# A change to a kernel

A Trainium2 kernel in raw Bass. Each change is traced through the code before it is run; then its result is given, and at the end why.

## The inputs

From the reference program:

~~~python
D_MODEL = 2048
BATCH = 1
SEQ = 256
DEPTH = 1
GDN_HEADS = 8
GDN_HEAD_DIM = 128
GDN_WIDTH = GDN_HEADS * GDN_HEAD_DIM
GDN_CONV = 4
GDN_CHUNK = 64
MOBA_HEADS = 8
MOBA_HEAD_DIM = 128
MOBA_WIDTH = MOBA_HEADS * MOBA_HEAD_DIM
MOBA_BLOCK = 256
MOBA_TOPK = 3
MOBA_QBLOCK = 64
ROPE_THETA = 500000.0
ROPE_DIM = MOBA_HEAD_DIM // 4
D_FF = 5632
FFN_CONV = 3
NORM_EPS = 1e-6
NEG_INF = -1e30
IN_SPLITS = (3 * GDN_WIDTH, GDN_HEADS, GDN_HEADS, GDN_WIDTH, 3 * MOBA_WIDTH, D_MODEL, D_MODEL)
IN_DIM = sum(IN_SPLITS)
MIX_WIDTH = D_MODEL
POOL_WIDTH = MIX_WIDTH // 2
RWKV_WIDTH = MIX_WIDTH - POOL_WIDTH
POOL_WINDOWS = (2, 4, 8, 16)
N_POOL_GROUPS = len(POOL_WINDOWS)
POOL_GROUP = POOL_WIDTH // N_POOL_GROUPS
HEAD_SIZE = 64
N_RWKV_HEADS = RWKV_WIDTH // HEAD_SIZE
D_DECAY_LORA = 64
D_AAA_LORA = 64
D_MV_LORA = 32
D_GATE_LORA = 160
D_FF_2 = 4 * D_MODEL
D_PLE = 256
GN_EPS = 64e-5
SHIFT_WIDTH = 3 * RWKV_WIDTH + D_DECAY_LORA + D_AAA_LORA + D_GATE_LORA
def setup_inputs(seed=0):
    out = dict(first_inputs(seed))
    for name, value in second_inputs(seed + 1).items():
        if name != "x":
            out[name + "_2"] = value
    return out
def setup_inputs(seed=0):
    import zlib
    import numpy as np
    out = dict(_drawn_inputs(seed))
    spreads = {}
    factors = {'ln1': 3.78,
     'gdn_norm': 6.972,
     'ln2': 3.351,
     'ffn_conv_bias': 6.657,
     'attn_norm_2': 3.914,
     'k_k_2': 59.2,
     'k_a_2': 3.153,
     'gn_g_2': 60.472,
     'gn_b_2': 63.992,
     'mlp_norm_2': 12.21,
     'ple_norm_2': 200.0,
     'final_norm_2': 21.348,
     'pool_scale_2': 3.318,
     'p_2': 8.0,
     'w_ple_gate_2': 8.0,
     'w_ple_proj_2': 8.0}
    for name, (base, spread) in spreads.items():
        noise = np.random.default_rng([zlib.crc32(name.encode()), seed]).standard_normal(out[name].shape)
        drawn = base * np.exp(spread * noise) if base else spread * noise
        out[name] = jnp.asarray(drawn.astype(out[name].dtype))
    for name, factor in factors.items():
        out[name] = (out[name] * factor).astype(out[name].dtype)
    return out
~~~

## The kernel

This version passes the check below. Parts that the changes do not touch are left out, as marked.

~~~python
import math
from contextlib import ExitStack
import numpy as np
import concourse.bass as bass
from concourse import mybir
F = mybir.dt.float32
FR = mybir.dt.float32r
I32 = mybir.dt.int32
ALU = mybir.AluOpType
ACT = mybir.ActivationFunctionType
AX = mybir.AxisListType
T = 256
D = 2048
# ... lines 14 to 34 left out
def constants():
# ... lines 36 to 54 left out
        same = (i[:, None] // (2 * b)) == (i[None, :] // (2 * b))
# ... lines 56 to 68 left out
    osel = np.zeros((128, 32))
    osel[:, 0:2] = 1.0
    put("osel", osel)
    hsel = np.zeros((128, 128))
# ... lines 73 to 84 left out
class Queue:
# ... lines 86 to 92 left out
    def wait(self, *tokens):
        for tok in tokens:
            if tok is None:
                continue
            sem, v = tok
            if self.seen.get(id(sem), 0) < v:
                self.seen[id(sem)] = v
                self.ops.append((sem, v))
                self.t = max(self.t, Queue.when(tok) + HOP)
    def do(self, fn, *tokens, chain=True, sig=True, cost=0.3):
        self.wait(*tokens)
        if chain:
            self.wait((self.sem, self.n) if self.n else None)
        self.ops.append((fn, self.sem if sig else None))
        self.t += cost
        if sig:
            return self.mark()
        return None
# ... lines 111 to 114 left out
    def dma(self, fn, sem, *tokens):
        self.wait(*tokens)
# ... lines 117 to 141 left out
NR = 3
NS = 4
def build(nc, io):
    with ExitStack() as ctx:
# ... lines 146 to 152 left out
        raw = sb("raw", [128, NR, 1024])
        shi = sb("shi", [128, NS, 1024], FR)
        slo = sb("slo", [128, NS, 1024], FR)
        at = nc.sbuf_base
# ... lines 157 to 163 left out
        AR = 21804
        rb = sb("rb", [128, T])[:, :]
        ar = sb("ar", [128, AR])
        psm = ctx.enter_context(nc.psum_tensor("psm", [128, 2, 1024], F))
        psb = ctx.enter_context(nc.psum_tensor("psb", [128, 4, 512], F))
        PE, V, A, P, SP = [Queue(sem(n), tail) for n, tail in
                           (("s_pe", PE_TAIL), ("s_v", 0.0), ("s_a", 0.0), ("s_p", 0.0), ("s_sp", 0.0))]
        s_raw = [sem(f"s_raw{i}") for i in range(NR)]
# ... lines 172 to 175 left out
        def C(name, a=0, n=None):
            s, k = CON[name]
            return con[:, s + a:s + a + (k - a if n is None else n)]
# ... lines 179 to 194 left out
        def gplan(key, w, row0, col0, ncols, nk, kc=2):
            tiles = [(w, row0 + 128 * k, kc, col0, ncols) for k in range(0, nk, kc)]
            plan.append((key, tiles))
        for g in range(6):
            gplan("moba", w_in, 0, 4112 + 512 * g, 512, 16)
        gplan("bd", w_in, 0, 3072, 16, 16, kc=16)
# ... lines 201 to 240 left out
            gplan("pg", io["w_ple_gate_2"][0], 0, 512 * g, 512, 16)
        tiles = [t for _, ts in plan for t in ts]
        def issue(j):
            w, r, kc, c, n = tiles[j]
            dst = raw[:, j % NR, 0:kc * n].rearrange("p (k n) -> p k n", k=kc)
            src = w[r:r + 128 * kc, c:c + n].rearrange("(k p) n -> p k n", p=128)
            SP.dma(lambda e: e.dma_start(dst, src), s_raw[j % NR], lo_tok.get(j - NR))
            begin = max(Queue.when(lo_tok.get(j - NR)) + 1.4, dma_free[0])
# ... lines 249 to 264 stand in the diff
        banks = [Bank(psb[:, i, :]) for i in range(4)]
        nb = [0]
        def bank():
            idle = [b for b in banks if not b.busy]
            b = min(idle, key=lambda b: max([Queue.when(t) for t in b.free], default=0.0))
            b.busy = True
            return b
        bgs = [[], [], []]
# ... lines 273 to 277 left out
        def bg_step(w):
            th = bgs[w]
            try:
                toks = next(th[0])
            except StopIteration:
                th.pop(0)
# ... lines 284 to 287 left out
        def bg_ready(until=0.0):
            asked = set()
            while True:
                lanes = [w for w in LANES if bgs[w] and w not in asked and due[w] <= max(PE.t, until)]
# ... lines 292 to 297 left out
        def fg_step():
            while fgs:
# ... lines 300 to 304 left out
        def fg_drain():
            while fgs:
                fg_step()
        def bg_until(done):
            while not done():
                lanes = [w for w in LANES if bgs[w]]
# ... lines 311 to 314 left out
        def bg_drain():
            bg_until(lambda: not any(bgs))
        def mm3(out, wh, wl, ah, al, nat, start, stop):
            ops = ((wh, ah), (wh, al), (wl, ah)) if not nat else ((ah, wh), (ah, wl), (al, wh))
            for i, (l, r) in enumerate(ops):
                PE.do(lambda e, l=l, r=r, st=(start and i == 0), sp=(stop and i == 2):
                      e.matmul(out, l, r, start=st, stop=sp, skip_group_check=True),
                      sig=False, chain=False, cost=0.0134 + 0.4167e-3 * r.shape[-1])
        def group(key, act, epi, needs=(), nat=False, fg=1):
            gkey, ts = plan[cur[0]]
            assert gkey == key, (gkey, key)
            cur[0] += 1
            nb[0] += 1
            slot = slots[nb[0] % 2]
            PE.wait(*needs)
            nk = sum(t[2] for t in ts)
# ... lines 331 to 338 stand in the diff
                sh = shi[:, j % NS, 0:kc * n].rearrange("p (k n) -> p k n", k=kc)
                sl = slo[:, j % NS, 0:kc * n].rearrange("p (k n) -> p k n", k=kc)
                for q in range(kc):
                    ah, al = act(k)
                    first, last = k == 0, k == nk - 1
                    if nat:
                        for t in range(2):
                            mm3(slot.ap[:, 512 * t:512 * t + n], sh[:, q, :], sl[:, q, :],
                                ah[:, 128 * t:128 * t + 128], al[:, 128 * t:128 * t + 128], True, first, last)
                    else:
                        for f in range((n + 127) // 128):
                            m = min(128, n - 128 * f)
                            mm3(slot.ap[0:m, 256 * f:256 * f + 256], sh[:, q, 128 * f:128 * f + m],
                                sl[:, q, 128 * f:128 * f + m], ah, al, False, first and f % 2 == 0, last)
                            if q < kc - 1 or f < (n + 127) // 128 - 1:
                                bg_ready()
                    k += 1
                fn, _ = PE.ops[-1]
# ... lines 357 to 364 stand in the diff
        def mms(lst, *tokens):
            PE.wait(*tokens)
            for i, (o, l, r, st, sp) in enumerate(lst):
                tok = PE.do(lambda e, o=o, l=l, r=r, st=st, sp=sp:
                            e.matmul(o, l, r, start=st, stop=sp, skip_group_check=True),
                            sig=(i == len(lst) - 1), chain=False,
                            cost=2 * max(0.112, 0.005 + 0.8334e-3 * columns(r)))
            return tok
        def trs(lst, *tokens):
            PE.wait(*tokens)
            for i, (o, a) in enumerate(lst):
                tok = PE.do(lambda e, o=o, a=a: e.transpose(o, a, C("ident")),
                            sig=(i == len(lst) - 1), chain=False, cost=0.112)
            return tok
        table = [None]
        def acost(ap, fn=ACT.Copy):
            own = {ACT.Sqrt: 1, ACT.Sin: 2, ACT.Ln: 3, ACT.Exp: 0, ACT.Tanh: 0}.get(fn, table[0])
# ... lines 382 to 386 left out
        def act(out, in_, fn, *tokens, scale=1.0, **kw):
            return A.do(lambda e: e.activation(out, in_, fn, scale=scale, **kw), *tokens, cost=acost(out, fn))
        def tt(out, a, b, op, *tokens, q=None):
            return (q or V).do(lambda e: e.tensor_tensor(out, a, b, op), *tokens, cost=vcost(out, q))
        def ts(out, a, s1, s2, o1, o2, *tokens, q=None):
            if o2 is None:
                return (q or V).do(lambda e: e.tensor_scalar(out, a, s1, None, o1), *tokens, cost=vcost(out, q))
            return (q or V).do(lambda e: e.tensor_scalar(out, a, s1, s2, o1, o2), *tokens, cost=vcost(out, q))
        def stt(out, a, s, b, o1, o2, *tokens):
            return V.do(lambda e: e.scalar_tensor_tensor(out, a, s, b, o1, o2), *tokens, cost=vcost(out))
        def rec(o, *tokens):
            return V.do(lambda e: e.reciprocal(o, o), *tokens, cost=0.16 + 6.3e-3 * columns(o))
        def hilo(h, l, src, *tokens, scale=1.0):
            ta = A.do(lambda e: e.activation(h, src, ACT.Copy, scale=scale), *tokens, cost=acost(h))
            if scale == 1.0:
                return V.do(lambda e: e.tensor_tensor(l, src, h.bitcast(F), ALU.subtract), ta, *tokens,
                            cost=vcost(l))
            return V.do(lambda e: e.scalar_tensor_tensor(l, src, scale, h.bitcast(F), ALU.mult, ALU.subtract),
                        ta, *tokens, cost=vcost(l))
# ... lines 406 to 408 left out
        for f in range(4):
            t_x.append(load(x[:, 4 * f:4 * f + 4, :], io["xt"][:, 4 * f:4 * f + 4, :]))
            if f < NR:
                issue(f)
        t_con = load(con[:, :], io["consts"])
        class Norm:
            def __init__(self, wname, ready, first=None, place=None, into=None):
                self.w, self.first, self.n, self.ready = wname, first, 0, ready
                self.h, self.l = into or (gh, gl)
                top = ar[:, AR - 3072:AR]
# ... lines 419 to 422 left out
                self.sq = self.sqs[0]
                self.toks, self.tp, self.rb = {}, [None, None], None
            def split(self, f, tok):
                for k in range(4 * f, 4 * f + 4):
                    ta = act(self.h[:, k, :], x[:, k, :], ACT.Copy, tok, *self.ready, scale=W(self.w, k, 1))
                for k in range(4 * f, 4 * f + 4):
                    self.toks[f] = stt(self.l[:, k, :], x[:, k, :], W(self.w, k, 1), self.h[:, k, :].bitcast(F),
                                       ALU.mult, ALU.subtract, ta)
            def squares(self, f, tok):
                for i in range(2 if self.first else 1):
# ... lines 433 to 435 left out
                    if i == 0:
                        ta = act(o, x[:, 4 * f:4 * f + 4, :].rearrange("p a b -> p (a b)"), ACT.Square, tok,
                                 self.tp[0], *self.ready)
                    else:
                        for k in range(4 * f, 4 * f + 4):
                            ta = act(o[:, 256 * (k % 4):256 * (k % 4) + 256], x[:, k, :], ACT.Square, tok,
                                     self.tp[1], scale=W(self.first, k, 1))
# ... lines 443 to 447 left out
            def part(self, f, tok):
                def first():
                    self.split(f, tok)
                    yield
                fgs.insert(0, first())
                fgs.append(self.squares(f, tok))
                if f == 3:
                    bgs[2].append(self.finish())
            def finish(self):
                while self.n < 4:
                    yield
                yield [t for t in self.tp if t]
                b = bank()
                n = 2 if self.first else 1
# ... lines 462 to 478 stand in the diff
                    self.r1 = r1
                b.free = (tv,)
                self.rb = tv
                yield ()
        hn = [None]
        def act_h(k):
            PE.wait(hn[0].toks[k // 4])
            return hn[0].h[:, k, :], hn[0].l[:, k, :]
        def need_rb():
            while hn[0].rb is None:
# ... lines 489 to 492 left out
        def in_rms(dst, ps, tp, *tokens):
            need_rb()
            return tt(dst, ps.rearrange("p (a b) -> p a b", a=4), bc(rb, 4), ALU.mult, tp, *tokens)
        class Al:
            def __init__(self, at=0):
                self.at = at
            def __call__(self, n, *shape):
                a = ar[:, self.at:self.at + n]
# ... lines 501 to 521 left out
        class Inv:
# ... lines 523 to 531 left out
            def run(self, mt, t_mt, inv_free, flat):
# ... lines 533 to 535 left out
                b = bank()
                m4 = b.ap.rearrange("p (m t n) -> p m t n", m=2, t=2)
                tp = trs([(m4[:, m // 2, m % 2, :], mt[:, m, :]) for m in range(4)], t_mt, *b.free)
                for t in range(2):
                    tt(SR[:, 1 - t, 1, :, :], mp[:, :, t, :], bc(C("nm0t"), 2), ALU.mult, t_mt, *inv_free, q=P)
                for t in range(2):
                    tq = tt(SR[:, t, 1, :, :], SR[:, t, 1, :, :], bc(C("ident"), 2), ALU.add, q=P)
                tt(L, mp[:, :, 0, :], m4[:, :, 1, :], ALU.add, tp, *inv_free)
                for t in range(2):
                    tv = tt(SR[:, t, 0, :, :], m4[:, :, t, :], bc(C("nm0"), 2), ALU.mult)
                b.free = (tv,)
                for t in range(2):
                    t_X = tt(SR[:, t, 0, :, :], SR[:, t, 0, :, :], bc(C("ident"), 2), ALU.add)
# ... lines 549 to 551 left out
                t_R = act(like(flat, 2), self.view(1, 2), ACT.Copy, t_X, tq)
                yield (t_X, tq)
                for l in range(6):
                    s = 2 << l
                    b = bank()
                    tp = mms([(like(b.ap[:, 128 * m:128 * m + 128], s), L[:, m, :], self.view(0, s, m), m == 0, True)
                              for m in range(2)], t_X, tq, *b.free)
                    tv = tt(Y, b.ap[:, 0:256].rearrange("p (a b) -> p a b", a=2), bc(C("lv", 128 * l, 128), 2),
# ... lines 560 to 562 left out
                    b, b2 = bank(), bank()
                    tp = mms([(b.ap[:, 128 * m:128 * m + 128], R[:, m, :], Y[:, m, :], m == 0, True)
                              for m in range(2)], tv, t_R, *b.free)
                    tp2 = mms([(b2.ap[:, 128 * m:128 * m + 128], Y[:, m, :], R[:, m, :], m == 0, True)
# ... lines 567 to 575 left out
                    if l < 5:
                        t_R = act(like(flat, 2 * s), self.view(1, 2 * s), ACT.Copy, toks[1])
                    yield (t_X,) if l < 5 else toks[1:]
                self.tok = toks[1]
        V.wait(t_par)
        A.wait(t_par)
        al = Al()
        gq, gk, gv = al(2048, 8), al(2048, 8), al(2048, 8)
        mbase = al.at
        mq, mk, mv = al(2048, 8), al(2048, 8), al(2048, 2)
        tbase = al.at
        al2 = Al(mbase)
        sz, mg = al2(2048, 8), al2(4096, 16)
        bd = al(32, 2)
        ls = al(160)
        wbase = al.at
# ... lines 592 to 599 stand in the diff
                yield from nm.squares(f, t_x[f])
            yield (t_con,)
            for q in (PE, V, A, P):
                q.wait(t_con)
            yield from nm.finish()
        bgs[2].append(first_norm())
        al = Al(wbase)
        rope_c, rope_s = al(256), al(256)
# ... lines 608 to 614 left out
        def sincos(out, quarter):
            V.do(lambda e: e.tensor_scalar(tmpa, ang, 1.0 / TWO_PI, quarter, ALU.mult, ALU.add))
            V.do(lambda e: e.tensor_scalar(tmpa, tmpa, MAGIC, None, ALU.add))
            V.do(lambda e: e.tensor_scalar(tmpa, tmpa, -MAGIC, None, ALU.add))
            V.do(lambda e: e.scalar_tensor_tensor(out, tmpa, -P1, ang, ALU.mult, ALU.add))
            V.do(lambda e: e.scalar_tensor_tensor(out, tmpa, -P2, out, ALU.mult, ALU.add))
            V.do(lambda e: e.scalar_tensor_tensor(out, tmpa, -P3, out, ALU.mult, ALU.add))
            V.do(lambda e: e.tensor_scalar(out, out, quarter * TWO_PI, 3.1415925, ALU.add, ALU.min))
            tv = V.do(lambda e: e.tensor_scalar(out, out, -3.1415925, None, ALU.max))
            return act(out, out, ACT.Sin, tv)
        tt_ = {}
        def tables():
            tt_["conv"] = ts(W("conv"), W("conv"), 0.5, None, ALU.mult, None)
            V.do(lambda e: e.tensor_copy(ang, posi.bitcast(I32)), t_pos)
            V.do(lambda e: e.tensor_scalar(ang, ang, C("invf"), None, ALU.mult))
# ... lines 630 to 632 left out
            yield (nm.rb,)
            b = bank()
            tp = trs([(b.ap[:, 128 * t:128 * t + 128], rb[:, 128 * t:128 * t + 128]) for t in range(2)],
                     nm.rb, *b.free)
            src = b.ap[:, 0:256].rearrange("p (a b) -> p a b", a=2)[:, :, 0]
            tt_["rbn"] = b_t = V.do(lambda e: e.tensor_copy(rbn, src), tp)
            b.free = (b_t,)
            yield ()
        bgs[2].append(tables())
# ... lines 642 to 649 left out
        def epi_v(g):
            def epi(ps, tp):
                bg_until(lambda: "rbn" in tt_)
                for t in range(2):
                    tok = act(mv[:, t, 512 * g:512 * g + 512], ps[:, 512 * t:512 * t + 512], ACT.Copy, tp, tt_["rbn"],
                              scale=rbn[:, t:t + 1])
# ... lines 656 to 658 left out
        hl_f, hh_f = lf[:, 0:2048], hf[:, 0:2048]
        mt0 = al.at
        mtmp = Al(mt0)
        bdr = ar[:, mt0 + 2192:mt0 + 2448]
# ... lines 663 to 667 left out
        def rope():
            while "rope" not in tt_:
                yield
            yield (tt_["rope"],)
            for buf, toks in ((mq, tq_), (mk, tk_)):
                for hp in range(4):
                    v2 = buf[:, 2 * hp:2 * hp + 2, :]
                    b = bank()
                    b2 = b.ap.rearrange("p (a b) -> p a b", a=2)
                    tp = mms([(b2, C("perm"), v2, True, True)], toks[hp // 2], *b.free)
                    tpl = tt(t1, v2, bc(rope_c, 2), ALU.mult, toks[hp // 2], tt_["rope"], q=P)
                    tv = tt(t2, b2, bc(rope_s, 2), ALU.mult, tp, tt_["rope"])
                    b.free = (tv,)
                    tv = tt(v2, t1, t2, ALU.add, tpl, tp)
                    P.wait(tv)
# ... lines 683 to 689 stand in the diff
            t_of = tro[-1]
            P.wait(tro[-1])
            A.wait(tro[-1])
            yield (tro[-1],)
            for h in range(w, 8, 2):
                b = bank()
                tp = mms([(b.ap[:, 0:128], mq[:, h, 0:128], mk[:, h, 0:128], True, True),
                          (b.ap[:, 128:384], mq[:, h, 128:256], mk[:, h, :], False, True)], tro[-1], *b.free)
                def ends(ap):
                    return ap[:, 0:512].rearrange("p (a b) -> p a b", a=2)[:, :, 0:128]
                tv = tt(ends(sm), ends(b.ap), bc(C("cm"), 2), ALU.add, tp)
                ta = act(sm[:, 128:256], b.ap[:, 128:256], ACT.Copy, tv)
                b.free = (ta,)
                yield (ta,)
                V.wait(ta)
                V.do(lambda e: e.tensor_reduce(st[:, 0:1], sm[:, 0:128], AX.X, ALU.max))
                V.do(lambda e: e.tensor_reduce(st[:, 1:2], sm[:, 128:384], AX.X, ALU.max), cost=0.45)
                tv = ts(st[:, 2:4], st[:, 0:2], -scale, None, ALU.mult, None)
                A.do(lambda e: e.activation(sm[:, 0:128], sm[:, 0:128], ACT.Exp, scale=scale, bias=st[:, 2:3],
                                            accum_out=st[:, 4:5]), tv)
                ta = A.do(lambda e: e.activation(sm[:, 128:384], sm[:, 128:384], ACT.Exp, scale=scale,
                                                 bias=st[:, 3:4], accum_out=st[:, 5:6]), tv, cost=0.6)
                yield (ta,)
                V.do(lambda e: e.reciprocal(st[:, 6:8], st[:, 4:6]), ta)
                ts(sm[:, 0:128], sm[:, 0:128], st[:, 6:7], None, ALU.mult, None)
                tv = ts(sm[:, 128:384], sm[:, 128:384], st[:, 7:8], None, ALU.mult, None)
                yield (tv,)
                b = bank()
                tp = trs([(b.ap[:, 128 * i:128 * i + 128], sm[:, 128 * i:128 * i + 128]) for i in range(3)],
                         tv, *b.free)
                ta = act(pt, b.ap[:, 0:384], ACT.Copy, tp)
                b.free = (ta,)
                V.wait(tp)
                yield (ta,)
                b = bank()
                tp = mms([(b.ap[:, 0:256], mv[:, 0, 128 * h:128 * h + 128], pt[:, 0:256], True, False),
                          (b.ap[:, 128:256], mv[:, 1, 128 * h:128 * h + 128], pt[:, 256:384], False, True)],
                         ta, *tv_, *b.free)
                ta = act(of, b.ap[:, 0:256], ACT.Copy, tp, t_of)
                b.free = (ta,)
                t_of = hilo(hh[:, 8 + h, :], hl[:, 8 + h, :], of, ta)
# ... lines 731 to 757 stand in the diff
        for g in range(2):
            group("moba", act_h, epi_copy(mk[:, 4 * g:4 * g + 4, :], tk_))
        for g in range(2):
            group("moba", act_h, epi_v(g), nat=True)
        bgs[0].append(rope())
        bdt = []
        def epi_bd(ps, tp):
            need_rb()
            bdt.append(tt(bdr[0:16, :], ps[0:16, 0:256], rb[0:16, :], ALU.mult, tp))
# ... lines 767 to 773 left out
        kdec = ls[:, 80:88]
        ea = ls[:, 88:96]
        dk = {}
        def decays():
            yield (bdt[0],)
            b = bank()
            PE.wait(bdt[0], *b.free)
            for t in range(2):
                tp = PE.do(lambda e, b=b, t=t: e.transpose(b.ap[:, 16 * t:16 * t + 16],
                                                           bdr[0:16, 128 * t:128 * t + 128],
                                                           C("ident")[0:16, 0:16]),
                           chain=False, sig=(t == 1), cost=0.112)
            tv = V.do(lambda e, b=b: e.tensor_copy(bd, b.ap[:, 0:32].rearrange("p (a b) -> p a b", a=2)), tp)
            b.free = (tv,)
            ta = act(beta, bd[:, :, 0:8], ACT.Tanh, tv, scale=0.5)
            dk["beta"] = ts(beta, beta, 0.5, 0.5, ALU.mult, ALU.add, ta)
# ... lines 790 to 793 left out
            ta = act(y2, y2, ACT.Exp, scale=-1.0)
            yield (ta,)
            tv = ts(y2, y2, 1.0, None, ALU.add, None, ta)
            ta = act(y2, y2, ACT.Ln, tv)
            yield (ta,)
            stt(y1, y1, 0.0, y2, ALU.max, ALU.add, ta)
            dk["g"] = t_g = stt(gg, y1, -1.0, bc(ea, 2), ALU.mult, ALU.mult)
            yield (t_g,)
            b = bank()
            utri_i = C("utri", 128, 128)
            tp = mms([(b.ap[:, 0:16], utri_i, gg.rearrange("p a b -> p (a b)"), True, True),
                      (b.ap[:, 16:24], C("ones"), gg[:, 0, :], False, True)], t_g, *b.free)
            ts(ngc, b.ap[:, 0:16].rearrange("p (a b) -> p a b", a=2), -1.0, None, ALU.mult, None, tp)
            tv = tt(kdec, b.ap[:, 16:24], ngc[:, 0, :], ALU.add)
            b.free = (tv,)
            dk["kdec"] = act(kdec, kdec, ACT.Exp, tv)
            yield ()
        bgs[2].append(decays())
# ... lines 812 to 814 left out
        def epi_gdn(g):
            dst = (gq, gk, gv)[g // 2][:, 4 * (g % 2):4 * (g % 2) + 4, :]
            def conv(tv):
                tq = None
                for s in range(4):
                    o = dst if s == 0 else cth
                    if s > 1:
                        for f in range(4):
                            tq = stt(dst[:, f, s:256], craw[:, f, 0:256 - s], W("conv", (3 - s) * 24 + 4 * g + f, 1),
                                     dst[:, f, s:256], ALU.mult, ALU.add, tq)
                        yield
                        continue
                    for f in range(4):
                        ta = act(o[:, f, s:256], craw[:, f, 0:256 - s], ACT.Copy, tv, tt_["conv"], g_tok.get(g - 1), tq,
                                 scale=W("conv", (3 - s) * 24 + 4 * g + f, 1))
                    if s:
                        tq = tt(dst[:, :, s:256], dst[:, :, s:256], cth[:, :, s:256], ALU.add, ta, q=P)
                    yield
                ta = act(cth, dst, ACT.Tanh, tq)
# ... lines 834 to 839 stand in the diff
                tv = in_rms(craw, ps, tp)
                fgs.append(conv(tv))
                return (tv,)
            return epi
        for g in range(6):
            group("gdn", act_h, epi_gdn(g))
        z_tok = []
        def epi_z(g):
            def epi(ps, tp):
                dst = sz[:, 4 * g:4 * g + 4, :]
                tv = in_rms(dst, ps, tp)
                ta = act(cth2, dst, ACT.Tanh, tv, scale=0.5)
                stt(dst, cth2, 1.0, dst, ALU.add, ALU.mult, ta)
                z_tok.append(ts(dst, dst, W("gnorm"), 0.5, ALU.mult, ALU.mult))
                A.wait(z_tok[-1])
                return (tv,)
            return epi
        al = Al(wbase)
# ... lines 858 to 860 left out
        gdn_al.append(Pieces([hh_f, hl_f, al(256)]))
        ya_tok, yo_tok = [], {}
        def gdn(w):
            al = gdn_al[w]
            gT, mt, qkt = al(512, 4), al(512, 4), al(512, 4)
            inv = Inv(al(1024), al(512))
            vn = al(512, 2, 2)
            kd = al(256, 2)
            eb = al(256, 2)
# ... lines 870 to 882 stand in the diff
                hs = (2 * hp, 2 * hp + 1)
                mats = [(h, t) for h in hs for t in range(2)]
                for m, (h, t) in enumerate(mats):
                    ta = act(gT[:, m, :], C("ones"), ACT.Copy, t_g, te, scale=gg[:, t, h:h + 1])
                yield (ta, te)
                PE.wait(te)
                b = bank()
                b4 = b.ap.rearrange("p (a b) -> p a b", a=4)
                tp = mms([(b4[:, m, :], gT[:, m, :], G1, m == 0, True) for m in range(4)], ta, *b.free)
                bk = bank()
                k4 = bk.ap.rearrange("p (a b) -> p a b", a=4)
                tpk = mms([(k4[:, m, :], gk[:, h, 128 * t:128 * t + 128], gk[:, h, 128 * t:128 * t + 128],
                            m == 0, True) for m, (h, t) in enumerate(mats)], tn, *bk.free)
                ta = act(eb, b4[:, 1:4:2, :], ACT.Exp, tp, te)
                for m, (h, t) in enumerate(mats):
                    tv = ts(gT[:, m, :], b4[:, m, :], ngc[:, t, h:h + 1], 0.0, ALU.add, ALU.min, tp, ta)
# ... lines 899 to 901 left out
                tq = tt(mt, gT, bc(G0, 4), ALU.mult, te, q=P)
                bq = bank()
                q4 = bq.ap.rearrange("p (a b) -> p a b", a=4)
                tpq = mms([(q4[:, m, :], gk[:, h, 128 * t:128 * t + 128], gq[:, h, 128 * t:128 * t + 128],
                            m == 0, True) for m, (h, t) in enumerate(mats)], tn, *bq.free)
                yield (tq, tpq)
                for m, (h, t) in enumerate(mats):
                    tv = stt(mt[:, m, :], k4[:, m, :], beta[:, t, h:h + 1], mt[:, m, :],
# ... lines 910 to 915 left out
                kg = gk[:, hs[0]:hs[0] + 2, 128:256]
                tt(kg, kg, eb, ALU.mult, ta, tpk, tpq, q=P)
                t_kg = tt(gq[:, hs[0]:hs[0] + 2, 128:256], gq[:, hs[0]:hs[0] + 2, 128:256], eb, ALU.mult, tpq, q=P)
                b = bank()
                b4 = b.ap.rearrange("p (a b) -> p a b", a=4)
                tp = trs([(b4[:, m, :], gv[:, h, 128 * t:128 * t + 128]) for m, (h, t) in enumerate(mats)],
                         g_tok[5], g_tok[4], *b.free)
                ta = act(vn, b.ap.rearrange("p (a b c) -> p a b c", a=2, b=2), ACT.Copy, tp)
                b.free = (ta,)
                b = bank()
                tp = trs([(b.ap[:, 128 * i:128 * i + 128], gk[:, h, 0:128]) for i, h in enumerate(hs)], *b.free)
                for i, h in enumerate(hs):
                    ta = act(kd[:, i, :], b.ap[:, 128 * i:128 * i + 128], ACT.Copy, tp, t_kdec,
                             scale=kdec[:, h:h + 1])
# ... lines 930 to 932 left out
                yield from inv.run(mt, t_mt, (te,) if te else (), mt[:, 0:2, :].rearrange("p a b -> p (a b)"))
                b = bank()
                tp = mms([(b.ap[:, 128 * i:128 * i + 128], inv.XT(2 * i), vn[:, i, 0, :], i == 0, True)
                          for i in range(2)], inv.tok, t_vn, *b.free)
                for i, h in enumerate(hs):
                    ta = act(u0[:, i, :], b.ap[:, 128 * i:128 * i + 128], ACT.Copy, tp, te,
                             scale=beta[:, 0, h:h + 1])
                b.free = (ta,)
                yield (ta,)
                b = bank()
                tp = mms([(b.ap[:, 128 * i:128 * i + 128], kd[:, i, :], u0[:, i, :], i == 0, True)
                          for i in range(2)], ta, *b.free)
                ta = act(S, b.ap[:, 0:256].rearrange("p (a b) -> p a b", a=2), ACT.Copy, tp, t_kg)
                b.free = (ta,)
                yield (ta, t_kg)
                b = bank()
                tp = mms([(b.ap[:, 128 * i:128 * i + 128], kg[:, i, :], S[:, i, :], i == 0, True)
                          for i in range(2)], ta, t_kg, *b.free)
                tv = tt(vn1, vn[:, :, 1, :], b.ap[:, 0:256].rearrange("p (a b) -> p a b", a=2),
                        ALU.subtract, tp, te)
                b.free = (tv,)
                yield (tv,)
                b = bank()
                tp = mms([(b.ap[:, 128 * i:128 * i + 128], inv.XT(2 * i + 1), vn1[:, i, :], i == 0, True)
                          for i in range(2)], tv, *b.free)
                for i, h in enumerate(hs):
                    ta = act(vn1[:, i, :], b.ap[:, 128 * i:128 * i + 128], ACT.Copy, tp,
                             scale=beta[:, 1, h:h + 1])
                b.free = (ta,)
                yield (ta, t_q, t_kg)
                b = bank()
                lst = []
                for i, h in enumerate(hs):
                    o = b.ap[:, 256 * i:256 * i + 256]
                    lst += [(o[:, 0:128], u0[:, i, :], qkt[:, 2 * i, :], i == 0, True),
                            (o[:, 128:256], vn1[:, i, :], qkt[:, 2 * i + 1, :], False, False),
                            (o[:, 128:256], S[:, i, :], gq[:, h, 128:256], False, True)]
                tp = mms(lst, ta, t_q, t_kg, *b.free)
                te = tp
                o2 = gv[:, hs[0]:hs[0] + 2, :]
                act(o2, b.ap.rearrange("p (a b) -> p a b", a=2), ACT.Copy, tp)
                ta = act(sq, b.ap, ACT.Square, tp)
# ... lines 975 to 990 stand in the diff
                yo_tok[hp] = te = tv
                yield ()
        for w in range(2):
            bgs[w].append(gdn(w))
        for g in range(2):
            group("z", act_h, epi_z(g))
        mg_tok = {}
        ga = [b[:, o:o + 1024].rearrange("p (a b) -> p a b", a=4) for b in (hf, lf) for o in (2048, 3072)]
        gate_tok = [None, None]
        def epi_gate(dst, *tokens):
            def epi(ps, tp):
                tv = in_rms(dst, ps, tp, gate_tok[1], *tokens)
                gate_tok[0] = act(dst, dst, ACT.Tanh, tv, scale=0.5)
                return (tv,)
            return epi
        def epi_branch(g, second):
            def epi(ps, tp):
                p4 = ps.rearrange("p (a b) -> p a b", a=4)
                dst = mg[:, 4 * g:4 * g + 4, :]
                if not second:
                    tv = stt(dst, cth2, 1.0, p4, ALU.add, ALU.mult, tp, gate_tok[0])
                    mg_tok[g] = gate_tok[1] = tv
                    return (tv,)
                tv = stt(cth2, ga[g], 1.0, p4, ALU.add, ALU.mult, tp, gate_tok[0])
                mg_tok[g] = tt(dst, dst, cth2, ALU.add)
                th.append(hilo(gh[:, 4 * g:4 * g + 4, :], gl[:, 4 * g:4 * g + 4, :], dst, mg_tok[g], gates_end,
                               scale=0.5))
# ... lines 1018 to 1021 left out
        for g in range(4):
            group("gate", act_h, epi_gate(cth2))
            if g == 0:
                bg_until(lambda: len(yb_tok) == 8)
                y_last = yb_tok[-2:]
            group("branch", act_y(8), epi_branch(g, False), needs=y_last)
        y_done = pe_tok[cur[1] - 1]
        for g in range(4):
            group("gate", act_h, epi_gate(ga[g], y_done))
        gates_end = pe_tok[cur[1] - 1]
        bg_until(lambda: len(yo_tok) == 4)
        for hp in range(4):
            ya_tok.append(hilo(hh[:, 2 * hp:2 * hp + 2, :], hl[:, 2 * hp:2 * hp + 2, :],
                               gv[:, 2 * hp:2 * hp + 2, :], *yo_tok.values()))
        th = []
# ... lines 1037 to 1047 left out
        nm = Norm("ln2", (pe_tok[cur[1] - 1], mg_tok[3]), into=(hh, hl))
        def act_m(k):
            PE.wait(th[k // 4])
# ... lines 1051 to 1053 left out
        while 3 not in nm.toks:
# ... lines 1055 to 1060 left out
        V.do(lambda e: e.tensor_scalar(W("fconv").rearrange("p (a b) -> p a b", a=3)[:, :, 0:n44],
                                       W("fconv").rearrange("p (a b) -> p a b", a=3)[:, :, 0:n44],
                                       0.5, None, ALU.mult))
        tw = ts(W("fbias", 0, n44), W("fbias", 0, n44), 0.5, None, ALU.mult, None)
        A.wait(tw, t_h[-1])
        V.wait(t_h[-1])
        u_tok = {}
        def epi_up(g, val):
            dst = uv if val else ug
            base = (n44 if val else 0) + 4 * g
            def conv(tv):
                for f in range(4):
                    c = base + f
                    ta = act(dst[:, f, :], craw[:, f, :], ACT.Identity, tv, u_tok.get(g - 1),
                             scale=W("fconv", 2 * 88 + c, 1), bias=W("fbias", c, 1))
                for f in range(4):
                    c = base + f
                    for s in (1, 2):
                        tv = stt(dst[:, f, s:256], craw[:, f, 0:256 - s], W("fconv", (2 - s) * 88 + c, 1),
# ... lines 1080 to 1082 left out
                if not val:
                    ta = act(cth, ug, ACT.Tanh, tv)
                    stt(ug, cth, 1.0, ug, ALU.add, ALU.mult, ta)
                    yield
                else:
# ... lines 1088 to 1090 left out
                    u_tok[g] = hilo(gh[:, o:o + 4, :], gl[:, o:o + 4, :], uv, tx, dn_tok.get(g - 2))
# ... lines 1092 to 1103 left out
        dn_tok[-1] = dn_tok[-2] = pe_tok[cur[1] - 1]
        wfa = par[:, PAR["ln1"][0]:PAR["ln1"][0] + 16]
        t_wfa = tt(wfa, W("fn1"), W("attn"), ALU.mult, t_h[-1])
        A.wait(t_wfa)
# ... lines 1108 to 1122 left out
        while 3 not in nm.toks:
# ... lines 1124 to 1150 left out
        P.wait(ready)
        V.wait(ready)
        A.wait(ready)
# ... lines 1154 to 1157 left out
        A.wait(t_small)
# ... lines 1159 to 1172 left out
        def pool(g, t_u):
            for wi in (2 * g, 2 * g + 1):
# ... lines 1175 to 1178 left out
                    V.do(lambda e, f=f, u=u: e.tensor_tensor_scan(pc[:, f, :], C("ones", 0, 16), u[:, f, 0:16], 0.0,
                                                             ALU.mult, ALU.add), t_u, x_done[-1])
# ... lines 1181 to 1201 left out
                for f in range(2):
                    ta = act(gh[:, 2 * wi + f, :], bk.ap[:, 256 * f:256 * f + 256], ACT.Copy, tp,
                             scale=W("pscale", 2 * wi + f, 1))
# ... lines 1205 to 1230 left out
        def epi_rkv(j, h):
            dst = (zr, zk, zv)[j]
            def mix(tv):
                for f in range(4):
                    ta = act(dst[:, 4 * h + f, :], rraw[:, f, :], ACT.Copy, tv, pooled.get(3) if h else None,
                             scale=omu[:, 8 * j + 4 * h + f:8 * j + 4 * h + f + 1])
# ... lines 1237 to 1265 left out
        def keys(h):
            yield (z_toks[(2, h)],)
            for f in range(4):
                ta = act(rraw[:, f, :], zk[:, 4 * h + f, :], ACT.Square, z_toks[(2, h)],
                         scale=W("k_k", 4 * h + f, 1))
# ... lines 1271 to 1291 left out
        def rwkv(c, s):
# ... lines 1293 to 1302 left out
            te = s.te
# ... lines 1304 to 1309 left out
            row = slice(32 * (c % 4), 32 * (c % 4) + 32)
            PE.wait(t_wu, t_au, t_gu, t_gv, *l_tok)
# ... lines 1312 to 1324 left out
            tv = V.do(lambda e: e.tensor_tensor_scan(lw, C("reset"), lw, 0.0, ALU.mult, ALU.add),
                      cost=0.69)
# ... lines 1327 to 1380 left out
            P.wait(t_G)
            first_inv.append(c)
            steps = rinv.run(G[:, :, 1, 0, :], t_G, (), t1)
            first = next(steps)
# ... lines 1385 to 1450 left out
        for h in range(2):
# ... lines 1452 to 1456 left out
            if h == 0:
# ... lines 1458 to 1465 left out
                A.wait(tz)
                V.wait(tz)
# ... lines 1468 to 1483 left out
        while 3 not in nm.toks:
# ... lines 1485 to 1494 left out
        A.wait(t_pp)
# ... lines 1496 to 1520 left out
        while 3 not in nm.toks:
# ... lines 1522 to 1559 left out
        SP.wait((s_out, 16 * nout[0]))
# ... lines 1561 to 1612 left out
~~~

## The check

Each version is built for the chip and then run in the instruction-level simulator with its race detector on. The run must end, and the outputs must be finite and agree with the reference within bounds. A version can fail by a data race, a semaphore race, a deadlock, NaN or inf, wrong values, a read of memory that it has not written, or a refusal by the build. The simulator fills memory that was never written with NaN and refuses most reads of bytes that still belong to an earlier tile. The race detector takes semaphore waits and drains, with what follows from them, as order. Queue order serves between TensorE's matmuls and transposes, except in the row-tile case below; on another engine it does not order a compute instruction's write after an earlier compute instruction's read, whatever the distance. It also counts as data races, when nothing orders them, two engines on one PSUM bank and 32-partition quadrant, reads included; two matmuls from different row tiles of one tiling mode into one bank and quadrant; and two Pool instructions in which different Q7 cores both read or both write the same 16 partitions, the cores being counted from each operand's start partition. A wait on an engine's compute instruction covers its earlier compute instructions. Most reads of SBUF or PSUM bytes last written under another tensor's name are refused, padding included.

## Change 1, to the kernel above

~~~diff
--- before.py
+++ after.py
@@ -249,16 +249,26 @@
             dma_free[0] = begin + 2.2
             Queue.ends[(id(s_raw[j % NR]), 16 * (j // NR + 1))] = dma_free[0]
         lo_tok, pe_tok = {}, {}
-        def split(j):
+        hi_tok = {}
+        def split_hi(j):
+            if j >= len(tiles):
+                return
             w, r, kc, c, n = tiles[j]
             m = kc * n
             s, q = j % NS, j % NR
             landed = (s_raw[q], 16 * (j // NR + 1))
-            th = A.do(lambda e: e.activation(shi[:, s, 0:m], raw[:, q, 0:m], ACT.Copy),
-                      landed, pe_tok.get(j - NS), chain=False, cost=0.22 + 0.82e-3 * m)
+            hi_tok[j] = A.do(lambda e: e.activation(shi[:, s, 0:m], raw[:, q, 0:m], ACT.Copy),
+                             landed, pe_tok.get(j - NS), chain=False, cost=0.22 + 0.82e-3 * m)
+        def split_lo(j):
+            if j >= len(tiles):
+                return
+            w, r, kc, c, n = tiles[j]
+            m = kc * n
+            s, q = j % NS, j % NR
+            landed = (s_raw[q], 16 * (j // NR + 1))
             lo_tok[j] = V.do(lambda e: e.tensor_tensor(slo[:, s, 0:m], raw[:, q, 0:m],
                                                        shi[:, s, 0:m].bitcast(F), ALU.subtract),
-                             landed, th, chain=False, cost=0.16 + 1.04e-3 * m)
+                             landed, hi_tok[j], chain=False, cost=0.16 + 1.04e-3 * m)
             if j + NR < len(tiles):
                 issue(j + NR)
         slots = [Bank(psm[:, i, :]) for i in range(2)]
@@ -331,8 +341,6 @@
             k = 0
             for ti, (w, r, kc, c, n) in enumerate(ts):
                 j = cur[1]
-                if j + NS - 1 < len(tiles):
-                    split(j + NS - 1)
                 first_toks = (lo_tok[j], *(slot.free if ti == 0 else ()))
                 bg_ready(max(Queue.when(t) for t in first_toks))
                 PE.wait(*first_toks)
@@ -357,8 +365,10 @@
                 PE.ops[-1] = (fn, PE.sem)
                 pe_tok[j] = PE.mark()
                 cur[1] += 1
+                split_hi(j + NS)
                 if ti == len(ts) - 1:
                     slot.free = epi(slot.ap, pe_tok[j])
+                split_lo(j + NS)
                 for _ in range(fg):
                     fg_step()
                 bg_ready()
@@ -462,17 +472,15 @@
                 tp = mms([(b.ap[:, 256 * i:256 * i + 256], C("ones"), self.acc[i][:, 256 * k:256 * k + 256],
                            i == 0 and k == 0, k == 3) for i in range(n) for k in range(4)],
                          *self.tp, *b.free)
-                tv = ts(rb, b.ap[:, 0:256], 1.0 / D, 1e-6, ALU.mult, ALU.add, tp)
-                ta = act(rb, rb, ACT.Sqrt, tv)
+                ta = act(rb, b.ap[:, 0:256], ACT.Sqrt, tp, scale=1.0 / D, bias=C("eps", 0, 1))
                 yield (ta,)
                 tv = rec(rb, ta)
                 if self.first:
                     r1, r2 = self.sq[:, 0:256], self.sq[:, 256:512]
                     V.do(lambda e: e.tensor_copy(r1, rb))
                     tt(r2, r1, r1, ALU.mult)
-                    stt(r2, b.ap[:, 256:512], 1.0 / D, r2, ALU.mult, ALU.mult)
-                    tv = ts(r2, r2, 1e-6, None, ALU.add, None)
-                    ta = act(r2, r2, ACT.Sqrt, tv)
+                    tv = stt(r2, b.ap[:, 256:512], 1.0 / D, r2, ALU.mult, ALU.mult)
+                    ta = act(r2, r2, ACT.Sqrt, tv, bias=C("eps", 0, 1))
                     yield (ta,)
                     rec(r2, ta)
                     tv = tt(rb, r1, r2, ALU.mult)
@@ -592,8 +600,8 @@
         nm = Norm("ln1", ())
         for f in range(4):
             nm.split(f, t_x[f])
-            if f < NS - 1:
-                split(f)
+            split_hi(f)
+            split_lo(f)
         hn[0] = nm
         def first_norm():
             for f in range(4):
@@ -683,7 +691,7 @@
                     tro.append(tv)
                     yield ()
             for w in range(2):
-                bgs[w] += [moba(w), qk_norm(w)]
+                bgs[w].append(moba(w))
         def moba(w):
             scale = 128 ** -0.5
             sm, st, pt, of = msets[w]
@@ -731,27 +739,31 @@
                 yb_tok.append(t_of)
                 yield ()
         g_tok, qn_tok = {}, {}
-        def qk_norm(w):
-            sq0 = (ar[:, wbase + 1024:wbase + 1536], hh_f[:, 0:512])[w]
-            t_m = yb_tok[-1]
-            for buf, sc, first in ((gq, 128 ** -0.5, 0), (gk, 1.0, 2)):
-                for hp in range(w, 4, 2):
-                    while first + hp // 2 not in g_tok:
-                        yield
-                    v2 = buf[:, 2 * hp:2 * hp + 2, :]
-                    ta = act(sq0, v2, ACT.Square, g_tok[first + hp // 2], t_m)
-                    b = bank()
-                    yield (ta, *b.free)
-                    tp = mms([(b.ap, C("ones"), sq0, True, True)], ta, *b.free)
-                    tv = ts(sq0, b.ap, 1e-6, None, ALU.add, None, tp)
-                    b.free = (tv,)
-                    ta = act(sq0, sq0, ACT.Sqrt, tv)
-                    yield (ta,)
-                    rec(sq0, ta)
-                    tn = stt(v2, v2, sc, sq0.rearrange("p (a b) -> p a b", a=2), ALU.mult, ALU.mult)
-                    A.wait(tn)
-                    yield (tn,)
-            qn_tok[w] = tn
+        def heads_norm(g):
+            buf = (gq, gk)[g // 2][:, 4 * (g % 2):4 * (g % 2) + 4, :]
+            sq, rr = hh_f[:, 0:1024].rearrange("p (a b) -> p a b", a=4), hh_f[:, 1024:1280]
+            yield (g_tok[g],)
+            ta = act(sq, buf, ACT.Square, g_tok[g])
+            yield (ta,)
+            b = bank()
+            tp = mms([(b.ap[32 * f:32 * f + 32, 0:256], C("osel"), sq[:, f, :], True, True) for f in range(4)],
+                     ta, *b.free)
+            ta = act(rr, b.ap[:, 0:256], ACT.Sqrt, tp, bias=C("eps", 0, 1))
+            b.free = (ta,)
+            yield (ta,)
+            tv = rec(rr, ta)
+            yield (tv,)
+            for i in range(2):
+                b = bank()
+                tp = mms([(b.ap[:, 256 * f:256 * f + 256], C("hsel")[64 * i + 32 * f:64 * i + 32 * f + 32, :],
+                           rr[64 * i + 32 * f:64 * i + 32 * f + 32, :], f == 0, True) for f in range(2)], tv, *b.free)
+                v2 = buf[:, 2 * i:2 * i + 2, :]
+                tn = stt(v2, v2, 128 ** -0.5 if g < 2 else 1.0, b.ap.rearrange("p (a b) -> p a b", a=2),
+                         ALU.mult, ALU.mult, tp)
+                b.free = (tn,)
+                yield ()
+            A.wait(tn)
+            qn_tok[g] = tn
         yb_tok = []
         for g in range(2):
             group("moba", act_h, epi_copy(mq[:, 4 * g:4 * g + 4, :], tq_))
@@ -834,6 +846,8 @@
                 yield
                 V.wait(tq)
                 g_tok[g] = stt(dst, cth, 1.0, dst, ALU.add, ALU.mult, ta)
+                if g < 4:
+                    bgs[2].append(heads_norm(g))
                 yield
             def epi(ps, tp):
                 fg_drain()
@@ -870,13 +884,13 @@
             u0, S = al(256, 2), eb
             vn1 = kd
             sq = inv.Y
-            while len(yb_tok) < 8 or 5 not in g_tok or len(qn_tok) < 2 or "kdec" not in dk:
+            while len(yb_tok) < 8 or 5 not in g_tok or len(qn_tok) < 4 or "kdec" not in dk:
                 yield
             t_g, t_beta, t_kdec = dk["g"], dk["beta"], dk["kdec"]
-            yield (g_tok[5], *yb_tok[-2:], qn_tok[w])
+            yield (g_tok[5], *yb_tok[-2:], qn_tok[3])
             for q in (PE, A, V, P):
-                q.wait(g_tok[5], *yb_tok[-2:], qn_tok[w])
-            tn = qn_tok[w]
+                q.wait(g_tok[5], *yb_tok[-2:], qn_tok[3])
+            tn = qn_tok[3]
             G0, G1 = C("utri", 0, 128), C("utri", 128, 128)
             te = None
             for hp in range(w, 4, 2):
@@ -975,16 +989,21 @@
                 b.free = (ta,)
                 yield (ta,)
                 b = bank()
-                tp = mms([(b.ap, C("ones"), sq, True, True)], ta, *b.free)
-                te = tp
-                tv = ts(sq, b.ap, 1.0 / 128, 1e-6, ALU.mult, ALU.add, tp)
-                b.free = (tv,)
-                ta = act(sq, sq, ACT.Sqrt, tv)
-                yield (ta, *z_tok)
-                rec(sq, ta)
+                tp = mms([(b.ap[32 * i:32 * i + 32, 0:256], C("osel"), sq[:, 256 * i:256 * i + 256], True, True)
+                          for i in range(2)], ta, *b.free)
+                rr = sq[0:64, 0:256]
+                ta = act(rr, b.ap[0:64, 0:256], ACT.Sqrt, tp, scale=1.0 / 128, bias=C("eps", 0, 1)[0:64, :])
+                b.free = (ta,)
+                yield (ta,)
+                tv = rec(rr, ta)
                 while len(z_tok) < 2:
                     yield
-                tt(o2, o2, sq.rearrange("p (a b) -> p a b", a=2), ALU.mult)
+                yield (tv, *z_tok)
+                b = bank()
+                te = tp = mms([(b.ap[:, 256 * i:256 * i + 256], C("hsel")[32 * i:32 * i + 32, :],
+                                sq[32 * i:32 * i + 32, 0:256], i == 0, True) for i in range(2)], tv, *b.free)
+                tv = tt(o2, o2, b.ap.rearrange("p (a b) -> p a b", a=2), ALU.mult, tp)
+                b.free = (tv,)
                 tv = tt(o2, o2, sz[:, hs[0]:hs[0] + 2, :], ALU.mult, *z_tok)
                 P.wait(tv)
                 A.wait(tv)
~~~

### Trace

1. The hunks in order.
- H1: `split` becomes `split_hi` (ScalarE: `raw` slot j%3 to `shi` slot j%4; waits `s_raw`, `pe_tok[j-4]`) and `split_lo` (VectorE: `slo`; then `issue(j+3)`).
- H2: the `split(j+3)` at the head of a tile is removed.
- H3: `split_hi(j+4)` is placed before `epi` and `split_lo(j+4)` after it.
- H4: `Norm.finish` lets ScalarE take Sqrt straight from bank `b` into `rb`, with bias `C("eps",0,1)`. The r2 path is changed likewise.
- H5: the prologue splits tiles 0..3 instead of 0..2.
- H6: `qk_norm` leaves lanes 0 and 1.
- H7: new `heads_norm(g)`: `hh_f[:,0:1280]`, `osel`, `hsel`, three banks per call, `qn_tok[0..3]`.
- H8: `heads_norm(g)` is queued on `bgs[2]` for g<4.
- H9: `gdn` waits for four tokens and uses `qn_tok[3]`.
- H10: the gdn output norm uses `osel` and `hsel` matmuls, two banks, `rr = sq[0:64,0:256]`.

2. H1, H2, H3, H5, the weight ring. Loads 0..2 are issued at the start. `split_lo(0)` issues load 3, which waits on `lo_tok[0]`. `split_hi(3)` waits on `s_raw[0] >= 32`. Splits 1, 2, 3 issue loads 4, 5, 6.
After tile 0, `split_hi(4)` uses slot 0 and raw 1, waits on `s_raw[1] >= 32` and `pe_tok[0]`. `split_lo(4)` then issues load 7 into raw 1 behind `lo_tok[4]`.
For j=7, tile 11 uses slot 3 and raw 2, with count 64, behind `pe_tok[7]`.
Is `shi` slot s overwritten while VectorE still reads it for tile j-4? PE waited on `lo_tok[j-4]` before `pe_tok[j-4]`, so `pe_tok.get(j - NS)` covers that read. `slo` is ordered by the same token through `hi_tok[j]`.
Past the last tile, `if j >= len(tiles): return` stops both halves. `lo_tok[j]` exists four tiles ahead of its use. If `epi` runs between the two halves it only delays `split_lo`, and load j+4 was already issued by `split_lo(j+1)`. The ring holds.

3. H4, the constant. No printed line of the passing version names `eps`; the lines of `constants()` that would put it are left out, as are the contents of `hsel`.

4. H4, the bank. Can ScalarE and VectorE both be on `b`? ScalarE reads `b.ap[:, 0:256]` in `ta`. With `self.first`, VectorE reads `b.ap[:, 256:512]` after `rec(rb, ta)`, which waited on `ta`, and `chain=True` carries that forward. `b.free = (tv,)` comes after `rec`, so it covers both readers.

5. H4, the write to `rb`. The first writer is now ScalarE instead of VectorE. The earlier readers are VectorE (`in_rms` and `epi_bd` among them) and PE (`trs` in `tables`). The write waits on `tp`, a PE token that covers the earlier transposes. `tp` also follows PE's waits on `slot.free`, which is the `in_rms` token, as long as that slot was reused before the next norm. The groups right before each later norm are left out.

6. H7, the first matmuls. `osel` is 128×32, so K=128 and M=32. The outputs go to partitions 0, 32, 64, 96 of one bank. These are column tiles in four different quadrants, so each `start=True` clears only its own quadrant.
All 128 partitions of columns 0:256 are written before the Sqrt reads them. If the left-out lines do not alter `osel`, rows 32f and 32f+1 hold the sums and the other 30 rows give sqrt(eps). That is finite, and so is its reciprocal.

7. H7, the broadcast matmuls. Take g=0, i=0, one bank `b`, one `mms` list:
- f=0: lhsT `hsel[0:32,:]`, rhs `rr[0:32,:]`, out `b.ap[:, 0:256]`, start True.
- f=1: lhsT `hsel[32:64,:]`, rhs `rr[32:64,:]`, out `b.ap[:, 256:512]`, start False.

For i=1 the rows are 64:96 and 96:128, into a second bank.
K=32 with operands starting at partitions 0 and 32 means row tiles 0 and 1 of one tiling mode. The Trainium skill, "TensorE: Matmul & The Clock Gate", takes the row tile from the operands' start partition and says such matmuls run concurrently. `hsel` has 128 columns, so M=128 and both outputs cover all four quadrants. A `Bank` is `psb[:, i, :]`, 512 fp32, one 2 KiB bank, so columns 0:256 and 256:512 share it.

Is anything placed between the two matmuls? `mms` does `PE.wait(*tokens)` once, before the loop. Each matmul goes out with `chain=False`, and `sig=(i == len(lst) - 1)` leaves f=0 without an increment that f=1 could wait on. Only queue order is left.
The Trainium skill, "PSUM — Partial Sum Buffer", says different row tiles cannot use one bank at once and software must synchronise them; measured, the collision is raised from 4 fp32 columns up, and these have 256. The check excludes queue order across row tiles. This is a PSUM conflict, present on every call, whatever the schedule.

8. Is the pair legal for the build? Both operands of each matmul start at the same partition, one of 0, 32, 64, 96. They are fp32 in SBUF, and the output has 256 columns, within 512. `row = slice(32 * (c % 4), ...)` in `rwkv` suggests start 96 is reachable, though its use is left out. The accumulate flags are sound: f=0 clears the bank's bits on all quadrants and f=1 overwrites columns whose bits are clear. No printed operand is refused.

9. H7, the scratch. `sq` is now `hh_f[:,0:1024]` and `rr` is `hh_f[:,1024:1280]`. The removed `qk_norm` waited on `t_m = yb_tok[-1]` and ran after `moba(w)` in its lane; both orders are gone. `moba` writes `hh[:, 8+h, :]`, which would start at column 2048 if `hh_f` maps onto heads 0..7. Whether `msets` or the rope temporaries use `hh_f` is left out.
Between calls: Square of g+1 overwrites `sq`, which PE read. ScalarE's Sqrt of g waited on that `tp`, and the chain covers it. Sqrt of g+1 overwrites `rr`, read by the broadcast matmuls, and `A.wait(tn)` closes that because `tn` waited on their `tp`.

10. H8, H9. `g_tok[g]` is set on the line before the append. Lane 2 runs its generators in order, so `qn_tok[3]` is the last VectorE `tn` and covers g=0..2. All four engines wait on it before `gdn` reuses `hh_f`.

11. H10. The `osel` pair writes quadrants 0 and 1 with K=128, which are column tiles. The Sqrt overwrites `sq[0:64,0:256]` only after `tp`. The `hsel` pair uses rows 0:32 and 32:64 into columns 0:256 and 256:512 of one bank, again in a single `mms` with no wait between them. This is the conflict of step 7 repeated for each hp.

12. Weighing. The row-tile conflict in `heads_norm(0)`, i=0, is certain on every schedule and comes first in time. H10 repeats it later. A race on `hh_f` from the dropped `t_m` is possible but rests on unprinted lines and would be of the same kind. A missing `eps` would stop the build earlier, but no printed line shows it missing. The forecast is a data race on a PSUM bank between two unordered row-tile matmuls.

Verdict before the run: it fails with a data race (chance of passing: 6 in 100).

### Result

The version failed with a data race.

~~~text
PsumBankConflict: PSUM bank conflict (core 0): PE WRITE(psb) and the earlier PE WRITE(psb) both use PSUM bank 4, partitions 0-31, and nothing orders them: the earlier instruction is PE instruction #1639 and engine PE is only synchronized with PE instructions through #1548. PSUM collision: two Tensor Engine matmuls from different row tiles (stationary operands at SBUF partitions 0 and 32, tiling mode 32x128) write the same PSUM bank quadrant (partitions 0-127 and 0-127) without ordering. The PE array runs different row tiles of one tiling mode concurrently; on trn2 this is NRT error 1004 (PSUM_COLLISION) at 4 or more fp32 columns per matmul and silently wrong sums at 1-2 columns.
Prior Instruction I-15044 :  PE Matmult wait:S[s_a]>=147 out=[dt.float32@psb_set:[[2048, 128], [1, 256]]] in=[dt.float32@hf_49_set+1024:[[4096, 32], [1, 256]], dt.float32@con_set+2305:[[2563, 32], [1, 128]]] start_tensor_calc=True stop_tensor_calc=True tile_size=(32, 128) tile_position=(0, 0) 
Current Instruction I-15045 :  PE Matmult out=[dt.float32@psb_set+256:[[2048, 128], [1, 256]]] in=[dt.float32@hf_49_set+132096:[[4096, 32], [1, 256]], dt.float32@con_set+84321:[[2563, 32], [1, 128]]] start_tensor_calc=False stop_tensor_calc=True tile_size=(32, 128) tile_position=(32, 0)  update:S[s_pe]++1
~~~

## Trying a fix

Step 7 found it: #1639 and its successor I-15045 are the f=0 and f=1 `hsel` matmuls, in tiling mode 32x128, writing bank 4. The second needs a wait on the first's own increment; this keeps one bank per pair. Step 11's gdn pair needs the same.

~~~diff
--- before.py
+++ after.py
@@ -756,6 +756,8 @@
             for i in range(2):
                 b = bank()
-                tp = mms([(b.ap[:, 256 * f:256 * f + 256], C("hsel")[64 * i + 32 * f:64 * i + 32 * f + 32, :],
-                           rr[64 * i + 32 * f:64 * i + 32 * f + 32, :], f == 0, True) for f in range(2)], tv, *b.free)
+                tp = tv
+                for f in range(2):
+                    tp = mms([(b.ap[:, 256 * f:256 * f + 256], C("hsel")[64 * i + 32 * f:64 * i + 32 * f + 32, :],
+                               rr[64 * i + 32 * f:64 * i + 32 * f + 32, :], f == 0, True)], tp, *b.free)
                 v2 = buf[:, 2 * i:2 * i + 2, :]
                 tn = stt(v2, v2, 128 ** -0.5 if g < 2 else 1.0, b.ap.rearrange("p (a b) -> p a b", a=2),
@@ -1001,6 +1003,9 @@
                 yield (tv, *z_tok)
                 b = bank()
-                te = tp = mms([(b.ap[:, 256 * i:256 * i + 256], C("hsel")[32 * i:32 * i + 32, :],
-                                sq[32 * i:32 * i + 32, 0:256], i == 0, True) for i in range(2)], tv, *b.free)
+                tp = tv
+                for i in range(2):
+                    tp = mms([(b.ap[:, 256 * i:256 * i + 256], C("hsel")[32 * i:32 * i + 32, :],
+                               sq[32 * i:32 * i + 32, 0:256], i == 0, True)], tp, *b.free)
+                te = tp
                 tv = tt(o2, o2, b.ap.rearrange("p (a b) -> p a b", a=2), ALU.mult, tp)
                 b.free = (tv,)
~~~

Each one-entry `mms` signals, and the second call waits on that PE token, so the two writes are ordered at both places. The wait names an increment already queued ahead on PE, so it cannot deadlock. Flags and banks are unchanged, and `te` still holds the last matmul. The remaining risk is the scratch in `hh_f`: the dropped `t_m` wait may expose a race with left-out users. The first call's Square and Sqrt drew no complaint, which favours a pass. Chance of passing: 77 in 100.

The patched version passed the check.

The run confirms that the wait between the `hsel` matmuls cures the fault in `heads_norm`, and that the whole kernel then passes; the patched version was not run on a chip. It gives up the overlap of the two row tiles, which separate banks could allow. The `gdn` edit passed together with the first one; no run tested it alone. The race feared on `hh_f` did not appear.

## Why change 1 failed

The deciding rule is in the message and in the Trainium skill, "PSUM — Partial Sum Buffer": different row tiles of one tiling mode must not write one bank and quadrant unless software orders them, even in disjoint columns. That page measures error 1004 from 4 fp32 columns per matmul up, so a chip would be harmed too. Before the change, `qk_norm` and the `gdn` norm each used a single K=128 matmul per bank, with `C("ones")`, so no row tiles met.

The trace in hindsight. Step 7 decided it, and the message bears out its row tiles. Step 2's semaphore counts recompute as 32, 32 and 64.

Steps 3, 5, 6 and 9 rested on left-out lines. The build went through, so `eps` exists (step 3) and the reported pair is legal (step 8). The patched version keeps the `rb` write of step 5 and still lacks the `t_m` wait of step 9, and the detector finds no race there. Step 11's second conflict was not reached in the failing run; the patch orders that pair too.

To carry over. When a change adds matmuls in different row tiles of one tiling mode, such as K=32 matmuls whose operands start at partitions 0 and 32, check for every pair that writes a common quadrant whether the outputs share a PSUM bank. If they do, disjoint columns and queue order are not enough: each needs its own bank, or something such as a semaphore wait must order the two.
